# A change to a kernel

A Trainium2 kernel in raw Bass. Each change is traced through the code before it is run; then its result is given, and at the end why.

## The inputs

From the reference program:

~~~python
D_MODEL = 1024
BATCH = 1
SEQ = 512
DEPTH = 2
BLOCK = 128
EPS = 1e-6
HEAD_DIM = 64
SB_HEADS = 8
SW_HEADS = 8
SW_KV_HEADS = 2
SW_GROUP = SW_HEADS // SW_KV_HEADS
WINDOW = 128
SB_WIDTH = SB_HEADS * HEAD_DIM
SW_Q_WIDTH = SW_HEADS * HEAD_DIM
SW_KV_WIDTH = SW_KV_HEADS * HEAD_DIM
EVEN_SPLITS = [SB_WIDTH, SB_WIDTH, SB_WIDTH, SW_Q_WIDTH, SW_KV_WIDTH, SW_KV_WIDTH]
EVEN_IN_WIDTH = sum(EVEN_SPLITS)
EVEN_OUT_WIDTH = SB_WIDTH + SW_Q_WIDTH
REL_BUCKETS = 32
REL_MAX_DIST = 128
MLA_HEADS = 16
MLA_NOPE_DIM = 64
MLA_ROPE_DIM = 32
MLA_V_DIM = 64
MLA_Q_RANK = 384
MLA_KV_RANK = 256
MLA_DOWN_WIDTH = MLA_Q_RANK + MLA_KV_RANK + MLA_ROPE_DIM
ROPE_THETA = 10000.0
FFN_HIDDEN = -(-8 * D_MODEL // (3 * 256)) * 256
N_EVEN = (DEPTH + 1) // 2
N_ODD = DEPTH // 2
F32 = jnp.float32
DEPTH_2 = 1
MIX_DIM = D_MODEL
RWKV_HEADS = 8
RWKV_HEAD_DIM = 64
RWKV_DIM = RWKV_HEADS * RWKV_HEAD_DIM
LORA_W = 64
LORA_A = 64
LORA_G = 128
DIFF_HEADS = 4
DIFF_HEAD_DIM = 64
Q_BLOCK = 128
def setup_inputs(seed=0):
    out = dict(first_inputs(seed))
    for name, value in second_inputs(seed + 1).items():
        if name != "x":
            out[name + "_2"] = value
    return out
def setup_inputs(seed=0):
    import zlib
    import numpy as np
    out = dict(_drawn_inputs(seed))
    spreads = {}
    factors = {'even_sinks': 2.958,
     'mla_q_norm': 8.0,
     'mla_kv_norm': 7.014,
     'k_k_2': 8.0,
     'ln_x_b_2': 5.959,
     'lambda_q1_2': 4.301,
     'lambda_k1_2': 4.157,
     'lambda_q2_2': 5.789,
     'conv_b_2': 3.486}
    for name, (base, spread) in spreads.items():
        noise = np.random.default_rng([zlib.crc32(name.encode()), seed]).standard_normal(out[name].shape)
        drawn = base * np.exp(spread * noise) if base else spread * noise
        out[name] = __import__('jax').numpy.asarray(drawn.astype(out[name].dtype))
    for name, factor in factors.items():
        out[name] = (out[name] * factor).astype(out[name].dtype)
    return out
~~~

## The kernel

This version passes the check below. Parts that the changes do not touch are left out, as marked.

~~~python
from contextlib import ExitStack
import math
import numpy as np
import concourse.bass as bass
from concourse import mybir
F32 = mybir.dt.float32
F32R = mybir.dt.float32r
I32 = mybir.dt.int32
ACT = mybir.ActivationFunctionType
ALU = mybir.AluOpType
AX = mybir.AxisListType
P = 128
SEQ = 512
D = 1024
KT = D // P
ST = SEQ // P
# ... lines 17 to 25 left out
LAM_INIT = 0.8 - 0.6
LEVELS = 7
UW = 2048
CONST_COLS = {}
def constants():
    q = np.arange(P)[:, None]
    k = np.arange(P)[None, :]
    cols = []
    def put(name, a):
        full = np.zeros((P, a.shape[1]), np.float32)
        full[: a.shape[0]] = a
        at = sum(c.shape[1] for c in cols)
# ... lines 38 to 45 stand in the diff
    put("neg_suffix", np.where(q >= k, -1, 0).astype(np.float32))
    put("neg_ones", -np.ones((P, P), np.float32))
    strict = (q < k).astype(np.float32)
    incl = (q <= k).astype(np.float32)
    put("pair_masks", np.concatenate([strict, incl, strict, incl], 1))
    for level in range(LEVELS):
        b = 1 << level
        m = (q // (2 * b) == k // (2 * b)) & (q % (2 * b) < b) & (k % (2 * b) >= b)
        put(f"level{level}", -m.astype(np.float32))
    m = np.arange(384)
    rel = 255 - m
    ok = (rel >= 0) & (rel < 128)
    relf = np.maximum(rel, 1).astype(np.float32)
    large = 16 + (np.log(relf / np.float32(16)) / np.float32(math.log(8.0)) * np.float32(16)).astype(np.int32)
    large = np.minimum(large, 31)
    bucket = np.where(np.maximum(rel, 0) < 16, np.maximum(rel, 0), large)
    onehot = np.zeros((33, 384), np.float32)
# ... lines 63 to 67 left out
    put("buckets", onehot)
    freq = (np.float32(10000.0) ** (-np.arange(16, dtype=np.float32) / np.float32(16))).astype(np.float32)
    rot = np.zeros((P, 4), np.float32)
# ... lines 71 to 142 left out
def build(nc, d, out, scratch, stages):
    units, first = units_of(stages, d)
    NU = len(units)
    norm_use, sq_base, split_base, n_sq, n_split = {}, {}, {}, 0, 0
# ... lines 147 to 160 left out
    with ExitStack() as ctx:
        def sb(name, shape, dt=F32):
            return ctx.enter_context(nc.sbuf_tensor(name, shape, dt))
        def sem(name):
            return ctx.enter_context(nc.semaphore(name))
        bank = [ctx.enter_context(nc.psum_tensor(f"bank{i}", [P, 512], F32)) for i in range(8)]
        nconst = d["const_cols"].shape[1]
        con = sb("con", [P, nconst])
        X = sb("X", [P, KT, SEQ])
        XH = sb("XH", [P, KT, SEQ], F32R)
        XL = sb("XL", [P, KT, SEQ], F32R)
# ... lines 172 to 175 left out
        masks = sb("masks", [P, 2, P], F32R)
        vec = sb("vec", [P, 3 * P])
# ... lines 178 to 180 left out
        def C(name):
            at, n = CONST_COLS[name]
            return con[:, at:at + n]
        ident = C("ident")
# ... lines 185 to 196 left out
        vcol, vat = {}, 0
        for name, n in VECTORS:
            vcol[name] = vat
            vat += n
        def V(name, i):
            return vec[:, vcol[name] + i:vcol[name] + i + 1]
        w_loaded = [sem("w_loaded0"), sem("w_loaded1")]
        w_hi_ready = sem("w_hi_ready")
# ... lines 205 to 211 stand in the diff
        turned_out = sem("turned_out")
        setup_ready = sem("setup_ready")
        bias_row = sem("bias_row")
        bias_row_ready = sem("bias_row_ready")
        bias_out = sem("bias_out")
        bias_back = sem("bias_back")
        bias_turned = sem("bias_turned")
# ... lines 219 to 232 left out
        gains_ready = sem("gains_ready")
        kv_normed = sem("kv_normed")
        norm_hi = sem("norm_hi")
        norm_lo = sem("norm_lo")
# ... lines 237 to 241 left out
        lin_ready = sem("lin_ready")
# ... lines 243 to 340 left out
        xtok = region(4096, ST, D)
# ... lines 342 to 414 left out
        mu1 = small[:, 56:70]
        ka1 = small[:, 70:74]
# ... lines 417 to 420 left out
        tabx = small[0:33, 48:56]
        epsb = small[:, 154:158]
        subg = small[:, 158:159]
        eps2 = small[:, 159:160]
        gain12 = small[:, 160:168]
        gain1c = small[:, 168:176]
# ... lines 427 to 429 left out
        brow = Sb[:, 0, :]
# ... lines 431 to 434 left out
        def V3(i, c, tap, half):
            at = c0 + 44 * tap + 22 * half + c
            return vec[:, bass.ds(i * 2 + at, 1)]
        def VB(i, c, half):
            at = vcol["conv_b_2"] + 22 * half + c
            return vec[:, bass.ds(i * 2 + at, 1)]
        OT_TILES = {"even": 4, "mla": 8, "mix2": 4}
        OT_AT = {"even": 4, "mla": 0, "mix2": 4}
# ... lines 443 to 491 left out
        def wv(u, n, kt):
            return [w[:, u % 2, 0:kt * n].rearrange("p (t n) -> p t n", n=n) for w in (w_hi, w_lo)]
# ... lines 494 to 499 left out
            return {"even": (turned_out, 1 + p + 1), "ffn0": (lin_free, out_tiles("even") + p + 1),
                    "mla": (down_added, down_base["ffn0"] + p + 1), "ffn1": (lin_free, out_tiles("mla") + p + 1),
                    "pre": (down_added, down_base["ffn1"] + p + 1), "post": (lin_free, out_tiles("mix2") + p + 1),
                    "fpre": (normed_out, p + 1), "fpost": (down_ready, down_base["ffn2"] + p + 1)}[name]
# ... lines 504 to 528 left out
        def half_blocks(x, level, odd):
            b = 1 << level
            return x.rearrange("p (n e b) -> p n e b", e=2, b=b)[:, :, odd, :]
        GN = ((4, 5, 6), (0, 1, 7))
        SBOFF = {0: 0, 1: 512, 3: 896, 2: 1024}
        SBANK = {0: (0, 0), 1: (1, 0), 3: (1, 384), 2: (2, 0)}
# ... lines 535 to 543 stand in the diff
                sp.dma_start(dst, src).then_inc(w_loaded[slot], 16)
            def load_plain(u):
                if u >= 2:
# ... lines 547 to 554 stand in the diff
                    gate, up, _ = ffn_weights(stage[:4])
                    load_plain(u)
                    load_plain(u + 1)
                    with sp.Fori(1, HT // 2) as i:
                        for c, w in enumerate((gate, up)):
                            sp.wait_ge(w_lo_ready, i * 2 + (u + c - 1))
                            load((u + c) % 2, w[:, bass.ds(i * 256, 256)].rearrange("(t p) n -> p t n", p=P))
                    u += HT
                elif stage.startswith("ffn"):
                    down = ffn_weights(stage[:4])[2]
                    load_plain(u)
                    load_plain(u + 1)
                    with sp.Fori(1, 5) as i:
                        for c in range(2):
                            sp.wait_ge(w_lo_ready, i * 2 + (u + c - 1))
                            src = down[bass.ds(i * (4 * P) + c * 2 * P, 2 * P), :]
                            load((u + c) % 2, src.rearrange("(t p) n -> p t n", p=P))
                    load_plain(u + 10)
                    u += HT // 2
                else:
                    load_plain(u)
                    u += 1
            for k in range(KT):
                sp.wait_ge(turned_out, 9 + k + 1)
                sp.dma_start(out[0].rearrange("(a p) n -> p a n", p=P)[:, :, P * k:P * (k + 1)],
                             xtok[:, :, P * k:P * (k + 1)]).then_inc(stored, 16)
            sp.wait_ge(stored, 16 * KT)
        @block.gpsimd
        def _(pool):
# ... lines 584 to 588 left out
            def sum_squares(name):
                for k in range(sq_count(name) - (name == "post")):
# ... lines 591 to 597 left out
                    else:
                        pool.wait_ge(sq_used, summed(j))
                        pool.tensor_tensor(acc, acc, squares[:, j % 3, :], ALU.add).then_inc(sq_used, 1)
            pool.dma_start(sinks, d["even_sinks"].broadcast_to([P, 8])).then_inc(side_loaded, 16)
            pool.dma_start(tabx[0:32, :], d["rel_bias_table"]).then_inc(side_loaded, 16)
            pool.dma_start(posb.bitcast(I32), d["positions"].broadcast_to([P, SEQ])).then_inc(pos_loaded, 16)
            sum_squares("even")
            pool.wait_ge(bias_row_ready, 1)
            pool.dma_start(scratch, brow[0:8, 0:384]).then_inc(bias_out, 16)
# ... lines 607 to 610 left out
            for s in stages:
# ... lines 612 to 618 left out
                if s == "mla":
# ... lines 620 to 622 left out
                    for half in range(2):
                        for h in range(8):
# ... lines 625 to 627 left out
                            pool.tensor_tensor(qc[64:96, h, :], qc[64:96, h, :], rtmp[64:96, h % 2, :],
                                               ALU.add).then_inc(rope_done, 1)
                if s == "mix2":
# ... lines 631 to 640 left out
                    for n in range(NCH):
                        for level in range(1, LEVELS):
                            for g in range(2):
                                at = (n * (LEVELS - 1) + level - 1) * 2 + g
                                if level == 1 and g == 0:
                                    pool.wait_ge(rw_am, 8 * n + 8)
                                if at >= 2:
                                    pool.wait_ge(rw_t, at - 1)
# ... lines 649 to 652 left out
        def _(act):
# ... lines 654 to 680 left out
            def high(name, p):
                k = tile_at(name, p)
                act.wait_ge(*x_ready(name, p))
                act.activation(XH[:, k, :], X[:, k, :], ACT.Copy, scale=gain_of(name, k)).then_inc(norm_hi, 1)
# ... lines 685 to 701 left out
            def attention(name):
                A = ATT[name]
                groups, g0, h0 = A["list"], A["g0"], A["h0"]
                def evacuate(n):
                    g = g0 + n
                    h, gi, tiles = groups[n]
                    lo, hi = tiles[0][3], tiles[-1][3] + P * tiles[-1][2]
# ... lines 709 to 711 left out
                    act.activation(PTb[:, g % 2, lo:hi], bank[3 + g % 2][:, lo:hi], ACT.Copy).then_inc(at_pt, 1)
# ... lines 713 to 731 left out
            def stick_breaking():
# ... lines 733 to 741 left out
                def weights(h):
                    act.wait_ge(sb_sum, h + 1)
                    for b, (lo, n) in enumerate(((0, 512), (512, 512), (1024, 256))):
                        last = act.activation(SBL[:, h % 3, lo:lo + n], bank[3 * (h % 2) + b][:, 0:n], ACT.Exp)
# ... lines 746 to 755 left out
            def out_pair(t):
# ... lines 757 to 759 left out
                act.activation(XH[:, t, :], bank[6 + t % 2][:, :], ACT.Copy).then_inc(sb_ohi, 1)
            def residual(stage, name):
                for u in tok_units(stage):
                    split(u + 1)
                    for t in range(2):
                        mean_square(name, 2 * (u - first[stage]) + t)
                for k in range(KT):
                    if k < KT - 1:
# ... lines 768 to 779 stand in the diff
                reciprocal_root("even")
# ... lines 781 to 786 stand in the diff
            def ffn_hidden_split(s, u0, j):
                for c in range(2):
                    k = 2 * j + c
                    act.activation(XH[:, k % 4, :], hid[:, k, :], ACT.Copy).then_inc(hs_hi, 1)
            def ffn(s):
                u0, h0 = first[s + "_up"], hid_base[s]
# ... lines 793 to 853 left out
                if s == "ffn2":
# ... lines 855 to 857 left out
                    for k in range(KT):
                        act.wait_ge(turned, 9 + k + 1)
                        act.activation(xtok[:, :, P * k:P * (k + 1)], bank[k][:, :].rearrange("p (a n) -> p a n", n=P),
                                       ACT.Copy).then_inc(turned_out, 1)
            def mla():
# ... lines 863 to 874 left out
                for k, at in ((2, 4), (0, 5), (1, 6)):
                    act.wait_ge(lin_free, L + at)
                    square(sq_base["q"] + (1, 2, 0)[k], cq[:, k, :], 384.0 ** -0.5)
                    if at == 5:
                        for i in range(2):
                            act.wait_ge(kv_normed, i + 1)
                            act.wait_ge(xh_free, xh_freed["mla"] + 3 + i + 1)
                            act.activation(XH[:, 3 + i, :], cq[:, 3 + i, :], ACT.Copy).then_inc(norm_hi, 1)
                for k in range(3):
                    act.activation(XH[:, k, :], cq[:, k, :], ACT.Copy, scale=gain_of("q", k)).then_inc(norm_hi, 1)
                L = lin_base["mla"] + 6
                for half in range(2):
# ... lines 887 to 890 left out
                    for u in tok_units(f"mla_kv{half}"):
                        split(u + 1)
                        for t in range(4):
                            act.wait_ge(lin_ready, L + t + 1)
# ... lines 895 to 898 left out
                    for u in tok_units(f"mla_q{half}"):
                        split(u + 1)
                        for t in range(4):
                            h = 4 * (u - first[f"mla_q{half}"]) + t
                            act.wait_ge(lin_ready, L + h + 1)
# ... lines 904 to 908 left out
            def mix2():
                act.wait_ge(gains_ready, 1)
# ... lines 911 to 929 left out
                for u in tok_units("rwkv_in"):
                    split(u + 1)
                    for t in range(2):
                        j = 2 * (u - first["rwkv_in"]) + t
                        act.wait_ge(lin_free, L + j + 1)
                        act.activation(rwkv_tile(j), shift[:, j % 3, :], ACT.Identity,
                                       scale=mu1[:, j:j + 1]).then_inc(lin_act, 1)
# ... lines 937 to 941 left out
                for t in range(4):
                    act.wait_ge(rw_pre, 2 * t + 1)
                    act.activation(sgw[:, t, :], bank[2 + (2 * t) % 4][:, :], ACT.Sigmoid,
                                   bias=V("w_decay0_2", t)).then_inc(rw_sig, 1)
                    act.wait_ge(rw_pre, 2 * t + 2)
                    act.activation(aa[:, t, :], bank[2 + (2 * t + 1) % 4][:, :], ACT.Sigmoid,
                                   bias=V("w_iclr0_2", t)).then_inc(rw_sig, 1)
# ... lines 949 to 963 left out
                for n in range(NCH):
# ... lines 965 to 972 left out
                    for level in range(1, LEVELS):
                        for g in range(2):
                            at = (n * (LEVELS - 1) + level - 1) * 2 + g
                            act.wait_ge(rw_t, at + 1)
                            if at >= 2:
                                act.wait_ge(rw_xx, at - 1)
# ... lines 979 to 992 left out
                for t in range(4):
# ... lines 994 to 996 left out
                    act.activation(XH[:, t, :], Xi[:, t % 2, :], ACT.Copy).then_inc(gn_hi, 1)
                for u in tok_units("mix_out"):
                    split(u + 1)
                    for t in range(2):
                        mean_square("post", 2 * (u - first["mix_out"]) + t)
                reciprocal_root("post")
# ... lines 1003 to 1009 stand in the diff
        def _(dve):
            links = [0]
            def link(ins):
                links[0] += 1
                ins.then_inc(dve_link, 1)
                dve.wait_ge(dve_link, links[0])
            def split(u):
# ... lines 1017 to 1019 left out
                for (to, frm), (hi, _) in zip(split_pieces(u, w_raw, w_lo), split_pieces(u, w_raw, w_hi)):
                    last = dve.tensor_tensor(to, frm, hi.bitcast(F32), ALU.subtract)
                last.then_inc(w_lo_ready, 1)
            def low(name, p):
                k = tile_at(name, p)
                dve.wait_ge(norm_hi, split_base[name] + p + 1)
                dve.scalar_tensor_tensor(XL[:, k, :], X[:, k, :], gain_of(name, k), XH[:, k, :].bitcast(F32),
                                         ALU.mult, ALU.subtract).then_inc(norm_lo, 1)
# ... lines 1028 to 1030 left out
            def head_pairs_out(s, gain):
                for t in range(OT_TILES[s]):
                    dve.wait_ge(ot_hi, ot_base[s] + t + 1)
                    dst = XL[:, OT_AT[s] + t, :]
                    hi = XH[:, OT_AT[s] + t, :].bitcast(F32)
                    dve.scalar_tensor_tensor(dst, bank[t % 2][:, :], 1.0 if gain is None else gain, hi,
                                             ALU.mult, ALU.subtract).then_inc(ot_lo, 1)
            def attention(name):
# ... lines 1039 to 1101 left out
                for n, (h, gi, tiles) in enumerate(groups):
# ... lines 1103 to 1106 left out
            def stick_breaking():
                def softplus(h):
                    dve.wait_ge(sb_ln, h + 1)
                    for b, (lo, n) in enumerate(((0, 512), (512, 512), (1024, 256))):
                        last = dve.scalar_tensor_tensor(SBL[:, h % 3, lo:lo + n], bank[3 * (h % 2) + b][:, 0:n], 0.0,
                                                        SBL[:, h % 3, lo:lo + n], ALU.max, ALU.add)
                    last.then_inc(sb_sp, 1)
                def out_pair(t):
                    dve.wait_ge(sb_ohi, t + 1)
                    dve.tensor_tensor(XL[:, t, :], bank[6 + t % 2][:, :], XH[:, t, :].bitcast(F32),
# ... lines 1117 to 1120 left out
                    if h % 2 == 0 and h >= 4:
                        out_pair(h // 2 - 2)
                out_pair(2)
                out_pair(3)
            def even():
# ... lines 1126 to 1150 stand in the diff
                    j = u - first["even_qkv"]
                    if j == 0:
                        dve.wait_ge(rstd_ready, norm_use["even"] + 1)
                    if j == 4:
                        columns(1)
                    for t in range(2 if j < 4 else 4):
                        dve.wait_ge(lin_ready, L + 1)
                        b = bank[L % 4]
                        if j < 2:
                            dve.scalar_tensor_tensor(qTa[:, 2 * j + t, :], b[:, :], 0.125, rstd, ALU.mult, ALU.mult)\
                                .then_inc(lin_free, 1)
                        elif j < 4:
                            dve.tensor_tensor(kTa[:, 2 * (j - 2) + t, :], b[:, :], rstd, ALU.mult).then_inc(lin_free, 1)
                        else:
# ... lines 1165 to 1170 stand in the diff
                for t in range(4):
                    dve.wait_ge(lin_ready, L + 1)
                    dve.tensor_tensor(qTb[:, t, :], bank[L % 4][:, :], rstd, ALU.mult).then_inc(lin_free, 1)
                    L += 1
                split(qb[1] + 2)
                dve.wait_ge(lin_ready, L + 1)
                dve.tensor_tensor(kTb, bank[L % 4][:, :], rstd, ALU.mult).then_inc(lin_free, 1)
                L += 1
                for t in range(4):
                    dve.wait_ge(lin_ready, L + 1)
                    dve.tensor_scalar(vb[:, t, :], bank[L % 4][:, 0:P], rcol[:, t:t + 1], None, ALU.mult).then_inc(lin_free, 1)
                    L += 1
                for j in range(4):
                    dve.wait_ge(bias_turned, j + 2)
# ... lines 1185 to 1188 left out
                head_pairs_out("even", None)
                residual("even_out", L, "ffn0")
            def residual(stage, L, name):
                for u in tok_units(stage):
                    split(u + 1)
                    for t in range(2):
                        n = 2 * (u - first[stage]) + t
                        dve.wait_ge(lin_ready, L + n + 1)
                        dve.tensor_tensor(X[:, n, :], X[:, n, :], bank[(L + n) % 4][:, :], ALU.add).then_inc(lin_free, 1)
# ... lines 1198 to 1207 left out
            def ffn(s):
# ... lines 1209 to 1262 left out
                with dve.Fori(0, 4) as i:
                    for c in range(2):
# ... lines 1265 to 1268 left out
                        for e in range(2):
                            j = 2 * c + e
                            dve.wait_ge(hs_hi, i * 4 + (hs0 + j + 1))
                            dve.tensor_tensor(XL[:, j:j + 1, :], hid[:, bass.ds(i * 4 + (4 + j), 1), :],
                                              XH[:, j:j + 1, :].bitcast(F32), ALU.subtract).then_inc(hs_lo, 1)
# ... lines 1274 to 1285 left out
                if name == "pre":
                    dve.wait_ge(gains_ready, 1)
                for p in range(KT):
                    n = DOWN_ORDER[s][p]
                    dve.wait_ge(down_ready, down_base[s] + p + 1)
                    dve.tensor_tensor(X[:, n, :], X[:, n, :], bank[p][:, :], ALU.add).then_inc(down_added, 1)
# ... lines 1292 to 1294 left out
            def add_normed():
                dve.wait_ge(rstd_ready, norm_use["post"] + 1)
                dve.wait_ge(first_normed, KT)
                for k in range(KT):
# ... lines 1299 to 1301 left out
                    dve.tensor_tensor(X[:, k, :], X[:, k, :], Y2[:, k, :], ALU.add).then_inc(normed_out, 1)
# ... lines 1303 to 1305 left out
            def last_norm():
# ... lines 1307 to 1309 left out
                for k in range(KT):
# ... lines 1311 to 1314 left out
                    else:
                        dve.wait_ge(sq_used, summed(j0 + k))
                        dve.tensor_tensor(sq_acc, sq_acc, squares[:, (j0 + k) % 3, :], ALU.add).then_inc(sq_used, 1)
                dve.wait_ge(rstd_ready, norm_use["fpost"] + 1)
                dve.wait_ge(f_kept, 1)
                for k in range(KT):
# ... lines 1321 to 1324 left out
                    dve.tensor_tensor(X[:, k, :], X[:, k, :], Y2[:, k, :], ALU.add).then_inc(normed_out, 1)
            def taps(i, c, half, t):
                dve.wait_ge(cv_act, i * 4 + (t + 1))
                dve.scalar_tensor_tensor(cv[:, t, 1:SEQ], raw_u[:, t, 0:SEQ - 1], V3(i, c, 1, half), cv[:, t, 1:SEQ],
                                         ALU.mult, ALU.add).then_inc(cv_one, 1)
                dve.wait_ge(cv_one, i * 4 + (t + 1))
                dve.scalar_tensor_tensor(cv[:, t, 2:SEQ], raw_u[:, t, 0:SEQ - 2], V3(i, c, 0, half), cv[:, t, 2:SEQ],
                                         ALU.mult, ALU.add).then_inc(cv_done, 1)
            def lambda_sums():
# ... lines 1334 to 1337 left out
                dve.tensor_reduce(lam[:, 0:2], odt[:, 0:2, 0:64], AX.X, ALU.add).then_inc(lam_prod, 1)
            def rope_table():
                rot = C("rotary")
                freq, phase, turn, sign = (rot[64:128, j:j + 1] for j in range(4))
# ... lines 1342 to 1355 left out
            def mla():
                L = lin_base["mla"]
                for u in tok_units("mla_down"):
# ... lines 1359 to 1362 left out
                    for t in range(2):
                        dve.wait_ge(lin_ready, L + 1)
# ... lines 1365 to 1368 left out
                        else:
                            dve.wait_ge(rope_ready, 1)
                            turn = rtmp[64:128, 1, :]
# ... lines 1372 to 1376 left out
                            dve.tensor_tensor(krope[64:96, :], krope[64:96, :], rtmp[64:96, 0, :],
                                              ALU.add).then_inc(krope_ready, 1)
# ... lines 1379 to 1384 left out
                for n in range(5):
                    k = (3, 4, 0, 1, 2)[n]
                    dve.wait_ge(norm_hi, split_base["kv"] + n + 1)
                    hi = XH[:, k, :].bitcast(F32)
# ... lines 1389 to 1440 left out
                            dve.scalar_tensor_tensor(X[:, k, :], X[:, k, :], V("final_norm", k), rstd1,
                                                     ALU.mult, ALU.mult).then_inc(first_normed, 1)
# ... lines 1443 to 1490 left out
                dve.scalar_tensor_tensor(to[:, 1:SEQ], shift[:, j % 3, 0:SEQ - 1], V("mu_shift_2", j),
                                         to[:, 1:SEQ], ALU.mult, ALU.add).then_inc(shift_in, 1)
# ... lines 1493 to 1499 left out
                    link(dve.tensor_scalar(RT[:, 3, :], a, V("k_a_2", t), ka1[:, t:t + 1], ALU.mult, ALU.add))
# ... lines 1501 to 1503 left out
                        last = dve.tensor_tensor_scan(RT[:, 4, chunk(n)], C("ones"), sgw[:, t, chunk(n)], 0.0,
                                                      ALU.mult, ALU.add)
# ... lines 1506 to 1529 left out
            def rwkv_chunks():
                for n in range(NCH):
# ... lines 1532 to 1541 left out
                    for level in range(1, LEVELS):
                        for g in range(2):
                            at = (n * (LEVELS - 1) + level - 1) * 2 + g
# ... lines 1545 to 1553 left out
                    dve.tensor_tensor(y, y, bank[2][:, :].rearrange("p (t c) -> p t c", c=CH), ALU.add).then_inc(rw_yc, 1)
# ... lines 1555 to 1591 left out
            dve.wait_ge(setup_loaded, 32)
            dve.tensor_copy(identR[:, :], ident).then_inc(setup_ready, 1)
            dve.wait_ge(turned, 1)
            dve.tensor_copy(vec[:, :], bank[0][:, 0:3 * P]).then_inc(turned_out, 1)
            dve.wait_ge(turned_out, 1)
# ... lines 1597 to 1599 left out
        def _(pe):
            def mean_squares(name):
                if norm_use[name]:
                    pe.wait_ge(rstd_ready, norm_use[name])
                pe.wait_ge(sq_used, all_summed(name))
                pe.matmul(bank[7][:, :], C("ones"), sq_acc, start=True, stop=True).then_inc(ss_ready, 1)
# ... lines 1606 to 1610 left out
            def feature_tile(u, kt, n, cols, M, x0, L, first_k=True, last_k=True, release=False):
                hi, lo = wv(u, n, kt)
# ... lines 1613 to 1619 left out
            def feature_pair(u, n, cols, L, name):
                hi, lo = wv(u, n, KT)
                for p in range(KT):
                    k = tile_at(name, p)
                    pe.wait_ge(norm_lo, split_base[name] + p + 1)
                    for t in range(2):
                        for j, (w, x) in enumerate(((hi, XH), (hi, XL), (lo, XH))):
                            m = pe.matmul(bank[(L + t) % 4][:, :], cols[t](w, k), x[:, k, :],
                                          start=(p == 0 and j == 0), stop=(p == KT - 1 and j == 2))
                        if p == KT - 1:
                            m.then_inc(lin_ready, 1)
            def token_tile(u, kt, n, cols, N, x0, s, L):
                hi, lo = wv(u, n, kt)
# ... lines 1633 to 1642 left out
            def whole(c0):
                return lambda w, k: w[:, k, c0:c0 + P]
            def linear(stage, L, release=False):
                for u in tok_units(stage):
                    unit(u)
                    for t in range(2):
# ... lines 1649 to 1651 left out
                        m.then_inc(lin_ready, 1)
# ... lines 1653 to 1655 left out
            def tick(u, at=6):
                pe.matmul(bank[at][:, 0:2], identR[:, :], identR[:, 0:2], start=True, stop=True).then_inc(w_used, 1)
# ... lines 1658 to 1666 left out
            def attention(name):
# ... lines 1668 to 1682 left out
                def turn(n):
                    g = g0 + n
                    h, gi, tiles = groups[n]
                    pe.wait_ge(at_p, g + 1)
                    if g >= 2:
                        pe.wait_ge(at_pt, g - 1)
                    for i, k0, nk, c in tiles:
                        for j in range(nk):
                            s = slice(c + P * j, c + P * (j + 1))
                            m = pe.transpose(bank[3 + g % 2][:, s], Pb[:, g % 3, s], ident)
                    m.then_inc(at_t, 1)
# ... lines 1694 to 1716 left out
            def stick_breaking():
# ... lines 1718 to 1730 left out
                def suffix(h):
                    pe.wait_ge(sb_sp, h + 1)
                    for j in (0, 1, 3, 2):
                        bk, c = SBANK[j]
                        o = bank[3 * (h % 2) + bk]
                        for e in range(j, 4):
                            m = pe.matmul(o[:, c + P * (e - j):c + SEQ - P * j], C("neg_suffix" if e == j else "neg_ones"),
# ... lines 1738 to 1752 left out
                    suffix(h)
                    if h >= 1:
                        values(h - 1)
                    if h + 2 < 8:
                        z(h + 2)
# ... lines 1758 to 1768 stand in the diff
                        if j < 4:
                            m = feature_tile(u, KT, 256, whole(P * t), P, 0, L)
                        else:
                            m = token_tile(u, KT, 256, lambda w, k: w[:, k, :], 256, 0, t, L)
                        m.then_inc(lin_ready, 1)
# ... lines 1774 to 1785 stand in the diff
                    unit(u)
                    for t in range(4):
                        if part == 0:
                            free(L + t)
                        m = feature_tile(u, 4, 512, whole(P * t), P, 4 * part, L + t, first_k=(part == 0), last_k=(part == 1))
                        if part == 1:
                            m.then_inc(lin_ready, 1)
# ... lines 1793 to 1797 left out
                feature_tile(u, KT, 256, whole(0), P, 0, L).then_inc(lin_ready, 1)
                L += 1
                for t in range(4):
                    free(L)
                    token_tile(u, KT, 256, whole(P), P, 0, t, L).then_inc(lin_ready, 1)
# ... lines 1803 to 1806 left out
                for j in range(4):
                    pe.matmul(bank[3 + j][:, :], C("flip"), winrev[:, 2 * j:2 * j + 2, :], start=True, stop=True)\
                      .then_inc(bias_turned, 1)
# ... lines 1810 to 1815 left out
            def ffn(s):
                name = s if s != "ffn2" else "fpre"
                u0, h0 = first[s + "_up"], hid_base[s]
                def first_pair():
                    pe.wait_ge(w_lo_ready, u0 + 1)
                    hi, lo = wv(u0, 256, KT)
                    for k in range(KT):
                        pe.wait_ge(norm_lo, split_base[name] + k + 1)
# ... lines 1824 to 1831 left out
                def pair(i, part):
                    pe.wait_ge(w_lo_ready, i * 2 + (u0 + part + 1))
                    for c in range(2):
                        b = (4, 2)[part] + c
                        if c == 0:
# ... lines 1837 to 1840 left out
                            elif s != "ffn2":
                                pe.wait_ge(lin_free, out_tiles({"ffn0": "even", "ffn1": "mla"}[s]) + KT)
                        hi, lo = wv(u0 + part, 256, KT)
# ... lines 1844 to 1857 left out
                def down_unit(slot, start, stop, ready):
                    hi, lo = wv(slot, D, 2)
# ... lines 1860 to 1893 left out
                pe.matmul(bank[0][:, :], C("ones"), sq_acc, start=True, stop=True).then_inc(ss_ready, 1)
                for k in range(KT):
# ... lines 1896 to 1900 left out
                    m.then_inc(turned, 1)
            def mla():
                L = lin_base["mla"]
                pe.wait_ge(down_added, down_base["ffn0"] + 4)
                for u in tok_units("mla_down"):
# ... lines 1906 to 1914 left out
                    for t in ((1, 0) if i == 1 else (0, 1)):
                        free(L)
                        feature_tile(u, KT, 256, whole(P * t), P, 0, L, release=(i == 2 and t == 1))\
                            .then_inc(lin_ready, 1)
# ... lines 1919 to 1922 left out
                for half in range(2):
                    for u in tok_units(f"mla_kv{half}"):
                        unit(u)
                        if half == 0:
                            pe.wait_ge(norm_lo, split_base["kv"] + 2)
                        for t in range(4):
                            free(L)
                            feature_tile(u, 2, D, whole(P * t), P, 3, L).then_inc(lin_ready, 1)
# ... lines 1931 to 1933 left out
                        for t in range(4):
                            free(L)
                            token_tile(u, 2, D, lambda w, k: w[:, k, 512:1024], 512, 3, t, L)\
                                .then_inc(lin_ready, 1)
                            L += 1
                        tick(u)
                    for u in tok_units(f"mla_q{half}"):
                        unit(u)
                        if half == 0:
                            pe.wait_ge(norm_lo, split_base["q"] + 3)
                        for t in range(4):
                            free(L)
                            feature_tile(u, 3, 512, whole(P * t), P, 0, L).then_inc(lin_ready, 1)
# ... lines 1947 to 1960 left out
            def mix2():
                L = lin_base["mix2"]
                pe.wait_ge(down_added, down_base["ffn1"] + 4)
                for u in tok_units("diff_in"):
# ... lines 1965 to 1969 left out
                    for t in range((0, 2, 2, 2, 4, 4)[j]):
# ... lines 1971 to 1975 left out
                        m.then_inc(lin_ready, 1)
                        L += 1
                    tick(u)
                    if j == 0:
# ... lines 1980 to 1982 left out
                        pe.matmul(bank[5][:, :], C("ones"), sq_acc, start=True, stop=True).then_inc(ss_first, 1)
                        pe.matmul(bank[7][:, :], C("ones"), sq_acc2, start=True, stop=True).then_inc(ss_ready, 1)
# ... lines 1985 to 2029 left out
            def rwkv_chunks():
                for n in range(NCH):
# ... lines 2032 to 2053 left out
                    for level in range(1, LEVELS):
                        last_level = level == LEVELS - 1
                        def t_part(g):
                            at = (n * (LEVELS - 1) + level - 1) * 2 + g
                            pe.wait_ge(rw_lvl, at + 1)
                            if level == 1:
                                pe.wait_ge(rw_x0c, 2 * n + g + 1)
                            else:
                                pe.wait_ge(rw_xn, at - 1)
# ... lines 2063 to 2066 left out
                        def x_part(g):
                            at = (n * (LEVELS - 1) + level - 1) * 2 + g
                            pe.wait_ge(rw_tc, at + 1)
# ... lines 2070 to 2114 left out
            def group_norm():
                def mean_and_gate(t):
                    if t >= 2:
                        pe.wait_ge(gn_out, t - 1)
                    pe.matmul(bank[GN[t % 2][0]][:, :], C("half_ones"), vv[:, t, :], start=True, stop=True)\
# ... lines 2120 to 2124 left out
                for t in range(4):
                    if t < 3:
                        mean_and_gate(t + 1)
                    pe.wait_ge(gn_cent, t + 1)
                    pe.matmul(bank[GN[t % 2][1]][:, :], C("half_ones"), NS[:, t % 2, :], start=True, stop=True)\
                      .then_inc(gn_var, 1)
                pe.wait_ge(gn_lo, 4)
            pe.wait_ge(setup_loaded, 32)
# ... lines 2133 to 2145 stand in the diff
         "mla_w_down", "mla_q_norm", "mla_w_uq", "mla_kv_norm", "mla_w_ukv", "mla_w_o", "ffn_w_gate", "ffn_w_up",
         "ffn_w_down", "final_norm", "w_in_2", "w_decay_up_2", "w_iclr_up_2", "w_gate_up_2", "w_out_2", "w_up_2",
         "w_down_2"]
LAMBDAS = ("lambda_q1_2", "lambda_k1_2", "lambda_q2_2", "lambda_k2_2")
def kernel(**inputs):
# ... lines 2151 to 2153 left out
    arrays = {n: np.ascontiguousarray(inputs[n]) for n in NAMES}
    rows = [np.asarray(inputs[n]).reshape(-1, P) for n, _ in VECTORS]
    rows.append(np.zeros((3 * P - sum(r.shape[0] for r in rows), P), np.float32))
    arrays["vec_rows"] = np.concatenate(rows)
    arrays["lambdas"] = np.concatenate([np.asarray(inputs[n]).reshape(1, -1) for n in LAMBDAS], 1)
    arrays["const_cols"] = constants()
# ... lines 2160 to 2168 left out
~~~

## The check

Each version is built for the chip and then run in the instruction-level simulator with its race detector on. The run must end, and the outputs must be finite and agree with the reference within bounds. A version can fail by a data race, a semaphore race, a deadlock, NaN or inf, wrong values, a read of memory that it has not written, or a refusal by the build. The simulator fills memory that was never written with NaN and refuses most reads of bytes that still belong to an earlier tile.

## Change 1, to the kernel above

~~~diff
--- before.py
+++ after.py
@@ -38,8 +38,8 @@
         CONST_COLS[name] = (at, a.shape[1])
         cols.append(full)
     put("ident", np.eye(P, dtype=np.float32))
+    put("ones", np.ones((P, P), np.float32))
     put("flip", np.eye(P, dtype=np.float32)[::-1])
-    put("ones", np.ones((P, P), np.float32))
     put("half_ones", (q // 64 == k // 64).astype(np.float32))
     put("mask_qk", np.where(k > q, NEG, 0).astype(np.float32))
     put("mask_kq", np.where(k <= q, NEG, 0).astype(np.float32))
@@ -205,7 +205,7 @@
         w_lo_ready = sem("w_lo_ready")
         w_used = sem("w_used")
         setup_loaded = sem("setup_loaded")
-        x_loaded = sem("x_loaded")
+        x_loaded = [sem(f"x_loaded{f}") for f in range(KT)]
         consts_loaded = sem("consts_loaded")
         side_loaded = sem("side_loaded")
         turned = sem("turned")
@@ -535,9 +535,8 @@
         block = ctx.enter_context(nc.Block())
         @block.sync
         def _(sp):
-            sp.dma_start(con[:, 0:P], d["const_cols"][:, 0:P]).then_inc(setup_loaded, 16)
+            sp.dma_start(con[:, 0:2 * P], d["const_cols"][:, 0:2 * P]).then_inc(setup_loaded, 16)
             sp.dma_start(vrow[:, :, :], d["vec_rows"].rearrange("(a p) n -> p a n", p=P)).then_inc(setup_loaded, 16)
-            sp.dma_start(xtok[:, :, :], d["x"][0].rearrange("(a p) n -> p a n", p=P)).then_inc(x_loaded, 16)
             def load(slot, src):
                 kt, n = src.shape[1], src.shape[2]
                 dst = w_raw[:, slot, 0:kt * n].rearrange("p (t n) -> p t n", n=n)
@@ -547,8 +546,12 @@
                     sp.wait_ge(w_lo_ready, u - 1)
                 load(u % 2, units[u][1])
             load_plain(0)
-            sp.dma_start(con[:, P:nconst], d["const_cols"][:, P:nconst]).then_inc(consts_loaded, 16)
-            u = 1
+            for f in range(KT):
+                sp.dma_start(xtok[:, :, P * f:P * (f + 1)],
+                             d["x"][0].rearrange("(a p) n -> p a n", p=P)[:, :, P * f:P * (f + 1)]).then_inc(x_loaded[f], 16)
+            load_plain(1)
+            sp.dma_start(con[:, 2 * P:nconst], d["const_cols"][:, 2 * P:nconst]).then_inc(consts_loaded, 16)
+            u = 2
             while u < NU:
                 stage = units[u][0]
                 if stage.endswith("_up"):
@@ -768,12 +771,9 @@
                         act.wait_ge(xh_free, xh_freed[name] + k + 1)
                     high(name, k)
             def even():
-                high("even", 0)
-                high("even", 1)
                 split(0)
-                for k in range(2, KT):
+                for k in range(KT):
                     high("even", k)
-                for k in range(KT):
                     mean_square("even", k)
                 qkv = tok_units("even_qkv")
                 split(qkv[0] + 1)
@@ -781,6 +781,7 @@
                 for u in qkv[1:] + tok_units("even_qb") + tok_units("even_kvb"):
                     split(u + 1)
                 stick_breaking()
+                act.wait_ge(side_loaded, 32)
                 attention("win")
                 head_pairs_out("even", None)
                 residual("even_out", "ffn0")
@@ -1003,7 +1004,6 @@
             exp_and_log()
             act.wait_ge(setup_ready, 1)
             act.wait_ge(turned_out, 1)
-            act.wait_ge(side_loaded, 32)
             for s in stages:
                 {"even": even, "mla": mla, "mix2": mix2}.get(s, lambda: ffn(s))()
         @block.vector
@@ -1126,25 +1126,11 @@
                 for f in range(KT):
                     dve.wait_ge(turned, f + 2)
                     dve.tensor_copy(X[:, f, :], bank[4 + f % 4][:, :]).then_inc(turned_out, 1)
-                    if f == 2:
+                    if f == 0:
                         split(0)
                     if f >= 1:
                         low("even", f - 1)
                 low("even", KT - 1)
-                dve.wait_ge(consts_loaded, 16)
-                dve.tensor_copy(masks[:, 0, :], C("mask_qk"))
-                dve.tensor_copy(masks[:, 1, :], C("mask_kq")).then_inc(setup_ready, 1)
-                dve.wait_ge(side_loaded, 32)
-                dve.memset(tabx[32:33, :], 1.0).then_inc(bias_row, 1)
-                at = vcol["final_norm"]
-                dve.tensor_scalar(gain1c, vec[:, at:at + KT], 1.0 / 32, None, ALU.mult)
-                at2 = vcol["ln_attn_pre_2"]
-                dve.tensor_tensor(gain12, vec[:, at:at + KT], vec[:, at2:at2 + KT], ALU.mult).then_inc(gains_ready, 1)
-                dve.tensor_scalar(subg, V("diff_subln_2", 0), 1.0 - LAM_INIT, None, ALU.mult)
-                dve.tensor_scalar(mu1, vec[:, vcol["mu_shift_2"]:vcol["mu_shift_2"] + 14], -1.0, 1.0, ALU.mult, ALU.add)
-                dve.tensor_scalar(ka1, vec[:, vcol["k_a_2"]:vcol["k_a_2"] + 4], -1.0, 1.0, ALU.mult, ALU.add)
-                dve.wait_ge(bias_turned, 1)
-                dve.tensor_copy(brow[0:8, 0:384], bank[3][0:8, 0:384]).then_inc(bias_row_ready, 1)
                 L = lin_base["even"]
                 for u in tok_units("even_qkv"):
                     split(u + 1)
@@ -1165,6 +1151,22 @@
                             dve.tensor_scalar(va[:, t, 256 * (j - 4):256 * (j - 3)], b[:, 0:256], rcol[:, t:t + 1], None,
                                               ALU.mult).then_inc(lin_free, 1)
                         L += 1
+                    if j == 0:
+                        dve.wait_ge(consts_loaded, 16)
+                        dve.tensor_copy(masks[:, 0, :], C("mask_qk"))
+                        dve.tensor_copy(masks[:, 1, :], C("mask_kq")).then_inc(setup_ready, 1)
+                        dve.wait_ge(side_loaded, 32)
+                        dve.memset(tabx[32:33, :], 1.0).then_inc(bias_row, 1)
+                        at = vcol["final_norm"]
+                        dve.tensor_scalar(gain1c, vec[:, at:at + KT], 1.0 / 32, None, ALU.mult)
+                        at2 = vcol["ln_attn_pre_2"]
+                        dve.tensor_tensor(gain12, vec[:, at:at + KT], vec[:, at2:at2 + KT], ALU.mult).then_inc(gains_ready, 1)
+                        dve.tensor_scalar(subg, V("diff_subln_2", 0), 1.0 - LAM_INIT, None, ALU.mult)
+                        dve.tensor_scalar(mu1, vec[:, vcol["mu_shift_2"]:vcol["mu_shift_2"] + 14], -1.0, 1.0, ALU.mult, ALU.add)
+                        dve.tensor_scalar(ka1, vec[:, vcol["k_a_2"]:vcol["k_a_2"] + 4], -1.0, 1.0, ALU.mult, ALU.add)
+                    if j == 1:
+                        dve.wait_ge(bias_turned, 1)
+                        dve.tensor_copy(brow[0:8, 0:384], bank[4][0:8, 0:384]).then_inc(bias_row_ready, 1)
                 qb = tok_units("even_qb")
                 split(qb[0] + 1)
                 split(qb[1] + 1)
@@ -1758,11 +1760,30 @@
                 values(7)
             def even():
                 L = lin_base["even"]
+                def turn(f):
+                    pe.wait_ge(x_loaded[f], 16)
+                    if f >= 4:
+                        pe.wait_ge(turned_out, f - 2)
+                    for i in range(ST):
+                        m = pe.transpose(bank[4 + f % 4][:, P * i:P * (i + 1)], xtok[:, i, P * f:P * (f + 1)], ident)
+                    m.then_inc(turned, 1)
+                for f in range(3):
+                    turn(f)
                 for u in tok_units("even_qkv"):
                     j = u - first["even_qkv"]
                     unit(u)
                     if j == 0:
-                        feature_pair(u, 256, (whole(0), whole(P)), L, "even")
+                        hi, lo = wv(u, 256, KT)
+                        for k in range(KT):
+                            if k + 3 < KT:
+                                turn(k + 3)
+                            pe.wait_ge(norm_lo, split_base["even"] + k + 1)
+                            for t in range(2):
+                                for i, (w, x) in enumerate(((hi, XH), (hi, XL), (lo, XH))):
+                                    m = pe.matmul(bank[t][:, :], w[:, k, P * t:P * (t + 1)], x[:, k, :],
+                                                  start=(k == 0 and i == 0), stop=(k == KT - 1 and i == 2))
+                                if k == KT - 1:
+                                    m.then_inc(lin_ready, 1)
                         L += 2
                     for t in range((0, 2, 2, 2, 4, 4)[j]):
                         free(L)
@@ -1774,12 +1795,12 @@
                         L += 1
                     tick(u)
                     if j == 0:
+                        mean_squares("even")
+                    if j == 1:
                         pe.wait_ge(setup_ready, 2)
-                        mean_squares("even")
                         pe.wait_ge(bias_row, 1)
-                        pe.matmul(bank[3][0:8, 0:384], tabx, C("buckets")[0:33, :], start=True, stop=True)\
+                        pe.matmul(bank[4][0:8, 0:384], tabx, C("buckets")[0:33, :], start=True, stop=True)\
                             .then_inc(bias_turned, 1)
-                        pe.wait_ge(bias_row_ready, 1)
                     if j == 2:
                         columns("even")
                 for part, u in enumerate(tok_units("even_qb")):
@@ -2133,13 +2154,6 @@
             for j in range(3):
                 m = pe.transpose(bank[0][:, P * j:P * (j + 1)], vrow[:, j, :], ident)
             m.then_inc(turned, 1)
-            pe.wait_ge(x_loaded, 16)
-            for f in range(KT):
-                if f >= 4:
-                    pe.wait_ge(turned_out, f - 2)
-                for i in range(ST):
-                    m = pe.transpose(bank[4 + f % 4][:, P * i:P * (i + 1)], xtok[:, i, P * f:P * (f + 1)], ident)
-                m.then_inc(turned, 1)
             for s in stages:
                 {"even": even, "mla": mla, "mix2": mix2}.get(s, lambda: ffn(s))()
 NAMES = ["x", "positions", "attn_norm", "ffn_norm", "even_w_in", "even_sinks", "even_w_out", "rel_bias_table",
~~~

### Trace

1. Hunks in order.
 - `constants()`: "ones" moves to columns P:2P, "flip" after it.
 - `x_loaded` becomes eight semaphores.
 - SP: the first constant DMA covers 0:2P, x arrives in eight slices of `xtok`, `load_plain(1)` is hoisted, the rest of `con` starts at 2P, and `u = 2`.
 - ACT `even`: `split(0)` first, then high(k) and mean_square(k) interleaved.
 - ACT: the wait `side_loaded, 32` moves to before `attention("win")`.
 - DVE: `split(0)` at f == 0. The setup block moves behind the j == 0 tiles, and the `brow` copy behind the j == 1 tiles, reading bank 4.
 - PE: transposes move into `even` and interleave with the first pair. `mean_squares` stays at j == 0, the bias matmul goes to j == 1 in bank 4, and `pe.wait_ge(bias_row_ready, 1)` is dropped.
 - PE prologue: the old x wait and transposes are removed.

2. Constants. `put` computes `at` from the widths already present, and ident and ones are both 128 wide. So ident is 0:128, ones 128:256, flip 256:384. The two DMAs split at 256 and share no column. `pe.wait_ge(setup_loaded, 32)` needs both setup DMAs in full, so `C("ones")` in `mean_squares` is loaded without `consts_loaded`. Masks are read by DVE after `consts_loaded, 16`. PE reads `buckets` after `setup_ready, 2`, which DVE raises after that wait, and flip comes still later.

3. x slices. Slice f fills `xtok[:, :, 128f:128f+128]`, four runs of 512 bytes per partition, with matching shapes on both sides. `turn(f)` waits `x_loaded[f], 16`, and each semaphore has one DMA, so no partial counts mix. Seven semaphores are added; the full count cannot be formed from the printed lines, and the core has 256, of which some are reserved.

4. Weight loads. Unit 0 goes to slot 0 and unit 1 to slot 1, neither needing a wait. The loop at `u = 2` then waits `w_lo_ready` 1 before slot 0. Previously unit 1 was loaded by the same plain path, so no unit is skipped or loaded twice.

5. Could the transposes deadlock with the pair? PE issues turn(0), (1), (2) into banks 4, 5, 6, then `unit(0)`. DVE copies f=0 at `turned` 2, raising `turned_out` to 2, then split(0). That needs ACT's split(0), now ACT's first act in `even`, which needs only the weight DMA and the earlier `turned_out` 1.
 - k=0: turn(3) into bank 7, then norm_lo 1. DVE gives it after copying f=1, already turned.
 - k=1: turn(4) wants turned_out 2 (f=0 copied, bank 4 free), then norm_lo 2, after the f=2 copy.
 - k=4: turn(7) wants turned_out 5, meaning f=3 copied out of bank 7. norm_lo 5 needs the f=5 copy, already turned.
 - k=7: norm_lo 8 comes from the final `low("even", KT - 1)`.
 Every wait is met by earlier work, so there is no cycle.

6. Accumulation. Banks 0 and 1 stay open while transposes hit banks 4 to 7, so no `first_mm` clear reaches them. The Trainium skill's PSUM page limits the clear to the bank written. Start is k=0, i=0, and stop is k=7, i=2. DVE reads `bank[L % 4]`, while PE now writes `bank[t]` literally; these agree if `lin_base["even"]` is a multiple of 4. Its definition is left out, but even is the first stage. Bank 0 held the vector transposes, and norm_lo 1 follows the DVE copy that raised turned_out 1.

7. Banks 6 and 7 after the pair. `tick` writes bank 6 and `mean_squares` bank 7. PE passed norm_lo 8, which needs norm_hi 8, which needs turned_out 9: all eight copies have completed. `identR` for the tick was signalled by setup_ready 1, awaited by ACT before its first high, so norm_lo carries that order too.

8. ACT interleaving. `high(k)` waits turned_out k+2, then mean_square(k) reads the same X tile. Three `squares` slots are drained by Pool's `sum_squares("even")`, which needs only these squares. Does the earlier square write collide with `xtok`, still being read for later f? `xtok` is a region view, and the allocation of `squares` and `sq_acc` is left out. The final output fills `xtok` without showing squares in use. This stays open, though squares serve every stage, mix2 included.

9. DVE at j == 0. split(1) pairs with ACT's `split(qkv[0] + 1)`, placed after the squares. Then rstd_ready comes from ACT, fed by PE's `mean_squares` at j == 0, which no longer waits for setup_ready 2. Without that removal a cycle would exist: DVE raises it only after the rstd tiles. At j == 1 PE computes its two tiles, then waits setup_ready 2 and bias_row 1, both raised at DVE's j == 0. DVE's j == 1 tiles come before its bias_turned wait, and PE gives those without it. No cycle.

10. The dropped `bias_row_ready` wait. Who next writes bank 4 on PE? qkv tiles use L % 4, so banks 0 to 3; tick uses 6. The flip matmuls write `bank[3 + j]`, hence bank 4 for j=1, after all the kvb tiles; then stick breaking uses `3 * (h % 2) + b`, hence bank 4 for h=1. The `free` waits there require lin_free far above 4, and any lin_free above 4 follows the `brow` copy on DVE's in-order queue. `columns("even")` at j == 2 is nearer: free(4), free(5) would ask only about lin_free 2, not covering the copy. Its bank is left out; only if it were 4 would this race.

11. Bias consumers. Pool waits bias_row_ready 1 before reading `brow`, and `tabx[32:33]` is set before bias_row. The DMA round trip ends before the flip matmuls, which DVE receives at bias_turned 2 onward. `brow` is `Sb[:, 0, :]`, now written after the first q tiles; formerly Pool's DMA out of it could overlap those same tile writes, which suggests disjoint storage. The region offsets are left out.

12. Late setup values. `gains_ready` is awaited in mix2 and at "pre". PE passes setup_ready 2 before stick breaking reads masks. Sinks belong to the window attention, and ACT's wait precedes that. DVE waits side_loaded itself at j == 0. The removed ACT wait also covered `tabx`, which no printed ACT line reads.

13. Weighing. No cycle, missing load or misplaced operand appears in the printed lines. The riskiest access is the bank 4 bias result without its old PE wait, closed for stick breaking by the lin_free waits in `free(L)`. What remains is the unseen bank of `columns` and the unseen placement of `squares` against `xtok`. The forecast is a pass.

Verdict before the run: it passes the check (chance of passing: 77 in 100).

### Result

The version passed the check. It also gave the right result on a Trainium2 chip.

## Why change 1 passed

A near version failed with a semaphore race:

~~~text
SemaphoreRace: PE (I-5436) waits for semaphore $106 x_loaded >= 16, which can be met by SP (I-55) (incremented it to 16) and also by SP (I-62) (incremented it to 128): on hardware the wait may pass after either.
~~~

From that version to this one:

~~~diff
--- before.py
+++ after.py
@@ -206,5 +206,5 @@
         w_used = sem("w_used")
         setup_loaded = sem("setup_loaded")
-        x_loaded = sem("x_loaded")
+        x_loaded = [sem(f"x_loaded{f}") for f in range(KT)]
         consts_loaded = sem("consts_loaded")
         side_loaded = sem("side_loaded")
@@ -549,5 +549,5 @@
             for f in range(KT):
                 sp.dma_start(xtok[:, :, P * f:P * (f + 1)],
-                             d["x"][0].rearrange("(a p) n -> p a n", p=P)[:, :, P * f:P * (f + 1)]).then_inc(x_loaded, 16)
+                             d["x"][0].rearrange("(a p) n -> p a n", p=P)[:, :, P * f:P * (f + 1)]).then_inc(x_loaded[f], 16)
             load_plain(1)
             sp.dma_start(con[:, 2 * P:nconst], d["const_cols"][:, 2 * P:nconst]).then_inc(consts_loaded, 16)
@@ -1762,5 +1762,5 @@
                 L = lin_base["even"]
                 def turn(f):
-                    pe.wait_ge(x_loaded, 16 * (f + 1))
+                    pe.wait_ge(x_loaded[f], 16)
                     if f >= 4:
                         pe.wait_ge(turned_out, f - 2)
~~~

The most fragile place is the sliced load of `x`. SP issues eight DMAs, one per f, and PE starts `turn(f)` as soon as one slice is in. This holds because each slice has its own semaphore: `x_loaded = [sem(f"x_loaded{f}") for f in range(KT)]`, `.then_inc(x_loaded[f], 16)` and `pe.wait_ge(x_loaded[f], 16)`. Only one DMA raises each semaphore, so 16 can only mean that slice has landed.

The near version raised one `x_loaded` from all eight DMAs and waited for `16 * (f + 1)`. The message says the wait for 16 can be met by I-55 (to 16) and also by I-62 (to 128). I-62 is likely the eighth slice load. The rule comes from the message and from the Trainium skill's DMA page: a DMA's 16 increments come from up to 16 engines that finish independently, so a shared count can reach 16 from parts of several loads while slice 0 is incomplete.

The rest of the move is ordered too. `turn(f)` for f of 4 or more waits `turned_out, f - 2` before it reuses a bank. `mean_squares("even")` no longer stands behind `setup_ready, 2`, which DVE now raises only after the j == 0 tiles that need `rstd_ready`.

The trace in hindsight. The forecast was right. Step 3 decided it: "each semaphore has one DMA, so no partial counts mix". Steps 5 and 10 recount correctly: turn(7) needs `turned_out` 5, and `lin_free` reaches 4 before the `brow` copy.

Steps resting on left-out lines or inference include 3 (the full semaphore count), 6 (`lin_base["even"]`), 8 (where `squares` and `sq_acc` lie against `xtok`), 10 (the body of `free`, the bank of `columns`) and 11 (the storage behind `Sb`). The simulator pass shows that none of these doubts was a fault in this version; it does not reveal the layouts. The chip run shows a right result once.

To carry over. When one DMA that a consumer waits for is split into several in flight, check that each partial wait is on a semaphore raised by that one DMA, not on a running count of a shared one.
